# A change to a kernel

A Trainium2 kernel in raw Bass. Each change is traced through the code before it is run; then its result is given, and at the end why.

## The inputs

From the reference program:

~~~python
D_MODEL = 1024
BATCH = 1
SEQ = 2048
DEPTH = 1
DEC_BATCH = 8
DEC_SEQ = 1
PAST_LEN = 8192
PAGE_SIZE = 128
HEAD_DIM = 128
MIX_WIDTH = D_MODEL
GDN_HEADS = (MIX_WIDTH // 2) // HEAD_DIM
GDN_DK = HEAD_DIM
GDN_DV = HEAD_DIM
GDN_CONV = 4
GDN_CHUNK = 64
GDN_QK = GDN_HEADS * GDN_DK
GDN_V = GDN_HEADS * GDN_DV
GDN_CONV_CH = 2 * GDN_QK + GDN_V
DSA_HEADS = (MIX_WIDTH - GDN_V) // HEAD_DIM
DSA_KV_HEADS = 2
DSA_GROUP = DSA_HEADS // DSA_KV_HEADS
DSA_Q = DSA_HEADS * HEAD_DIM
DSA_KV = DSA_KV_HEADS * HEAD_DIM
IDX_HEADS = 8
IDX_DIM = 64
INDEX_W_SCALE = (IDX_HEADS * IDX_DIM) ** -0.5
TOPK_MAX = 256
Q_BLOCK = 128
NUM_BUCKETS = 32
MAX_DISTANCE = 128
D_FF = 2816
FFN_CONV = 3
EPS = 1e-6
_SPLIT_SIZES = (GDN_CONV_CH, GDN_V, GDN_HEADS, GDN_HEADS, DSA_Q, DSA_KV, DSA_KV, IDX_HEADS * IDX_DIM, IDX_DIM, IDX_HEADS)
D_IN = sum(_SPLIT_SIZES)
SPLIT_POINTS = tuple(int(p) for p in np.cumsum(_SPLIT_SIZES)[:-1])
kernel_name = 'hybrid_gdn_dsa_convffn_step'
~~~

The reference program's inputs, by name, type and shape:

~~~text
x_prompt: float32 [1, 2048, 1024]
x_sample: float32 [8, 1, 1024]
cache_k: float32 [1, 640, 128, 2, 128]
cache_v: float32 [1, 640, 128, 2, 128]
cache_idx_k: float32 [1, 640, 128, 64]
state_gdn: float32 [1, 8, 4, 128, 128]
state_gdn_conv: float32 [1, 8, 3, 1536]
state_ffn_conv: float32 [1, 8, 2, 5632]
page_table: int32 [8, 64]
rel_bias: float32 [32, 4]
norm_mix: float32 [1, 1024]
w_in: float32 [1, 1024, 3664]
gdn_conv_w: float32 [1, 4, 1536]
gdn_a_log: float32 [1, 4]
gdn_dt_bias: float32 [1, 4]
gdn_out_norm: float32 [1, 128]
q_norm: float32 [1, 128]
k_norm: float32 [1, 128]
w_out: float32 [1, 1024, 1024]
norm_ffn: float32 [1, 1024]
w_up: float32 [1, 1024, 5632]
ffn_conv_w: float32 [1, 3, 5632]
ffn_conv_b: float32 [1, 5632]
w_down: float32 [1, 2816, 1024]
~~~

## The kernel

This version passes the check below. Parts that the changes do not touch are left out, as marked.

~~~python
from contextlib import ExitStack, contextmanager
import itertools
import math
import numpy as np
import concourse.bass as bass
from concourse import mybir
F32 = mybir.dt.float32
F32R = mybir.dt.float32r
BF16 = mybir.dt.bfloat16
I32 = mybir.dt.int32
U32 = mybir.dt.uint32
ALU = mybir.AluOpType
# ... lines 13 to 15 left out
P = 128
SEQ, DEC, D = 2048, 8, 1024
KD = D // P
# ... lines 19 to 21 left out
TOK = SEQ + DEC
# ... lines 23 to 39 left out
FF = 2816
NF = FF // P
CONVW = CONV_CH // P
# ... lines 43 to 62 left out
        self.eng, self.sem, self.n, self.base, self.per = eng, sem, 0, 0, None
# ... lines 64 to 76 left out
class Ctx:
    def __init__(self, nc, stack, name):
        self.nc, self.stack, self.name, self.all = nc, stack, name, []
    def sb(self, name, shape, dt=F32):
        return self.stack.enter_context(self.nc.sbuf_tensor(f"{self.name}_{name}", shape, dt))
    def ps(self, name, shape, dt=F32):
        return self.stack.enter_context(self.nc.psum_tensor(f"{self.name}_p_{name}", shape, dt))
    def sem(self, name):
        s = self.stack.enter_context(self.nc.semaphore(f"{self.name}_{name}"))
        self.all.append(s)
        return s
# ... lines 88 to 111 left out
        block = open_block(nc, stack, c)
        @block.gpsimd
        def _(pool):
            pool.memset(K.ident[:, :], 0.0).then_inc(s_base, 1)
            pool.memset(K.ones[:, :], 1.0).then_inc(s_base, 1)
            pool.memset(K.below[:, :], BIG).then_inc(s_base, 1)
            pool.wait_ge(s_base, 4 + 3)
            pool.affine_select(out=K.ident[:, :], in_=K.ident[:, :], compare_op=ALU.not_equal, fill=1.0,
                               base=0, pattern=[[-1, P]], channel_multiplier=1)
            pool.affine_select(out=K.upto[:, :], in_=K.ones[:, :], compare_op=ALU.is_ge, fill=0.0,
                               base=0, pattern=[[1, P]], channel_multiplier=-1)
            pool.affine_select(out=K.before[:, :], in_=K.ones[:, :], compare_op=ALU.is_gt, fill=0.0,
                               base=0, pattern=[[1, P]], channel_multiplier=-1)
            pool.affine_select(out=K.after[:, :], in_=K.ones[:, :], compare_op=ALU.is_gt, fill=0.0,
                               base=0, pattern=[[-1, P]], channel_multiplier=1)
            pool.affine_select(out=K.below[:, :], in_=K.below[:, :], compare_op=ALU.is_ge, fill=-BIG,
                               base=384, pattern=[[-1, 896]], channel_multiplier=1).then_inc(s_rel, 1)
            pool.drain()
        @block.sync
        def _(sp):
            credit(sp, c)
            sp.dma_start(K.rb[:, :, :], rel_bias.rearrange("(o b) h -> o b h", o=1).broadcast_to([P, BUCKETS, QH]))\
              .then_inc(s_load, 16)
            sp.wait_ge(s_load, 4 + 16)
# ... lines 136 to 141 left out
        last = dve.tensor_scalar(K.near[:, h, :], ge, diff[:, 0, h:h + 1], None, ALU.mult)
# ... lines 143 to 150 left out
def project(nc, K, x_prompt, x_sample, norm_mix, w_in, k_norm, outs):
    RING = 4
    with phase(nc, "proj") as (c, stack):
# ... lines 154 to 167 left out
        s_w, s_gain, s_sum, s_mean, s_root, s_inv, s_norm, s_turn, s_ht, s_mm, s_out, s_span, s_step = (
# ... lines 169 to 173 left out
        block = open_block(nc, stack, c)
# ... lines 175 to 177 left out
        def _(sp):
            for t in range(TILES):
                if t == 1:
                    sp.dma_start(gain[:, :], norm_mix.rearrange("(k p) -> p k", p=P), allow_slow_non_contiguous=True).then_inc(s_gain, 16)
                if t == 2:
                    sp.dma_start(k_gain[:, :], k_norm.rearrange("(o d) -> o d", o=1).broadcast_to([P, HD])).then_inc(s_k_gain, 16)
                if t >= RING:
                    sp.wait_ge(s_turn, t - RING + 1)
                if t < NT:
                    sp.dma_start(x[t % RING][:, :], x_prompt[t * P:(t + 1) * P, :]).then_inc(s_load[t % RING], 16)
                else:
                    sp.dma_start(x[t % RING][0:DEC, :], x_sample).then_inc(s_load[t % RING], 16)
            for i in range(2):
                sp.dma_start(K.w_chan[i][:, :, :], rows[:, :, C_IQ + i * P:C_IQ + (i + 1) * P]).then_inc(K.s_w_chan[i], 16)
            sp.wait_ge(s_out, TILES)
            sp.dma_start(outs["s_idx"], K.small[0:DEC, NT, 2 * GH:2 * GH + ID]).then_inc(s_store, 16)
            sp.dma_start(outs["s_v"], K.v[0:DEC, NT, :]).then_inc(s_store, 16)
            sp.wait_ge(s_k_norm, TILES)
            sp.dma_start(outs["s_k"], K.k[0:DEC, NT, :]).then_inc(s_store, 16)
            sp.wait_ge(s_store, 16 * (3 + 5 * NT // 4))
        @block.gpsimd
        def _(pool):
            pool.iota(span[:, :], pattern=[[-1, 256]], base=P, channel_multiplier=1, allow_small_or_imprecise_dtypes=True).then_inc(s_span, 1)
            for t in range(TILES):
                pool.wait_ge(s_k_norm, t + 1)
                if t >= 2:
                    pool.wait_ge(s_k_turn, t - 1)
                pool.tensor_copy(st[t % 2][:, 0:KVH, :], K.k[:, t, :].rearrange("p (g d) -> p g d", g=KVH))
                for half in range(2):
                    last = pool.tensor_copy(st[t % 2][:, KVH, half * ID:(half + 1) * ID], K.small[:, t, 2 * GH:2 * GH + ID])
                last.then_inc(s_st, 1)
# ... lines 209 to 337 left out
def channels(nc, K, w_in, conv_w, conv_state, outs):
    WIDTH, BANKS = 412, 3
# ... lines 340 to 356 left out
    with phase(nc, "chan") as (c, stack):
        w = K.w_chan
        pre = [c.sb(f"pre{b}", [P, 3 + TOK]) for b in range(2)]
# ... lines 360 to 363 left out
        taps = c.sb("taps", [P, 4, CONVW])
        rows = c.sb("rows", [DEC * 3, CONV_CH])
        p_g = [c.ps(f"g{b}", [P, 512]) for b in range(BANKS)]
        p_x = c.ps("x", [P, 512])
        s_taps, s_zero, s_step, s_state, s_past = (c.sem(n) for n in ("taps", "zero", "step", "state", "past"))
        s_held, s_iqst = c.sems("held"), c.sems("iqst", IQS)
        s_mm, s_high, s_lo, s_evac, s_hist, s_conv, s_silu = (c.sem(n) for n in ("mm", "high", "lo", "evac", "hist", "conv", "silu"))
        s_old, s_kept, s_tail = (c.sem(n) for n in ("old", "kept", "tail"))
        s_w, s_st = K.s_w_chan, c.sems("st")
# ... lines 373 to 375 left out
        wv = w_in.rearrange("(k p) n -> p k n", p=P)
        block = open_block(nc, stack, c)
# ... lines 378 to 380 left out
        def _(sp):
            side = Beside(sel.sync(sp), sel.total())
            def load(n):
# ... lines 384 to 386 left out
                sp.dma_start(w[n % 2][:, :, :], wv[:, :, starts[what] + m * P:starts[what] + (m + 1) * P]).then_inc(s_w[n % 2], 16)
            for i in range(2):
                sp.dma_start(held[i], wv[:, :, C_IQ + (2 + i) * P:C_IQ + (3 + i) * P]).then_inc(s_held[i], 16)
            sp.dma_start(rows[:, :], conv_state).then_inc(s_past, 16)
# ... lines 391 to 393 left out
            for u in range(FROM):
                g, m = divmod(u, IQS)
                cols, at = plain(g), m * WIDTH
                keep = min(cols.stop, SEQ) - cols.start
# ... lines 398 to 423 left out
            sp.dma_start(outs["p_gconv"], rows[0:3, :]).then_inc(s_state, 16)
            sp.dma_start(outs["s_gconv"][:, 2, :], rows[3:3 + DEC, :]).then_inc(s_state, 16)
# ... lines 426 to 433 left out
        def _(pe):
# ... lines 435 to 446 left out
            for u in range(FROM):
                g, m = divmod(u, IQS)
                if g == 0:
                    pe.wait_ge(s_w[m] if m < 2 else s_held[m - 2], 16)
# ... lines 451 to 456 left out
            for n in range(IQS, CHUNKS):
                what, m = kind(n)
                pe.wait_ge(s_w[n % 2], n // 2 * 16)
                for idx in range(NG):
                    project(n * NG + idx, w[n % 2][:, :, :], cols_of(idx))
                    if what == "conv" and idx == 2:
# ... lines 463 to 466 left out
                        pe.transpose(p_x[0:3 + DEC, 0:P], pre[m % 2][:, SEQ:SEQ + 3 + DEC], K.ident[:, :]).then_inc(s_hist, 1)
            side.rest()
        @block.scalar
        def _(act):
            side = Beside(sel.scalar(act), sel.total())
            def take(n, idx):
# ... lines 473 to 476 left out
                if what == "conv":
# ... lines 478 to 482 left out
                    act.activation(pre[m % 2][:, 3 + cols.start:3 + cols.stop], src, ACT.Copy).then_inc(s_evac, 1)
# ... lines 484 to 488 left out
            for u in range(FROM):
                g, m = divmod(u, IQS)
                cols, at = plain(g), m * WIDTH
                keep = min(cols.stop, SEQ) - cols.start
# ... lines 493 to 499 left out
                act.activation(pre[0][:, at:at + keep].bitcast(F32R), src[:, 0:keep], ACT.Copy).then_inc(s_high, 1)
                if u == 3:
                    act.wait_ge(s_old, 1)
                    act.activation(past[:, :, :].rearrange("p v j -> p (v j)"), p_x[:, 0:CONVW * DEC * 3], ACT.Copy).then_inc(s_kept, 1)
            for n in range(IQS, CHUNKS):
                what, m = kind(n)
                for idx in range(NG):
                    side.until(share(n * NG + idx, KD))
                    take(n, idx)
                    if what == "conv" and idx == 4:
                        act.wait_ge(s_hist, m + 1)
                        act.activation(rows[0:3 + DEC, m * P:(m + 1) * P], p_x[0:3 + DEC, 0:P], ACT.Copy).then_inc(s_tail, 1)
# ... lines 512 to 517 left out
        def _(dve):
# ... lines 519 to 536 left out
            for u in range(FROM):
                g, m = divmod(u, IQS)
                cols, at = plain(g), m * WIDTH
                keep = min(cols.stop, SEQ) - cols.start
# ... lines 541 to 547 left out
            for b in range(2):
                dve.memset(pre[b][:, 0:3], 0.0).then_inc(s_zero, 1)
# ... lines 550 to 559 left out
class Events(dict):
    def __init__(self, c):
        super().__init__()
        self.c = c
    def __missing__(self, name):
        self[name] = self.c.sem(name)
        return self[name]
# ... lines 567 to 573 stand in the diff
            lands = Ctx(nc, landing, "mix")
            w = lands.sb("w", [P, KD, D])
            m = [lands.sb(f"m{b}", [P, KD, P]) for b in range(2)]
        wl, ml = c.sb("wl", [P, KD, D], F32R), two("ml", [P, KD, P], F32R)
        wh, mh, x = c.sb("wh", [P, KD, D], F32R), two("mh", [P, KD, P], F32R), two("x", [P, D])
        xn = c.sb("xn", [P, D])
        stat = two("stat", [P, 4])
        gain = c.sb("gain", [P, KD])
        p_y = [c.ps(f"y{b}", [P, 2, 512]) for b in range(2)]
        p_t = [c.ps(f"t{b}", [P, KD, P]) for b in range(2)]
        s_w = c.sems("w", KD)
# ... lines 585 to 591 stand in the diff
        @block.sync
        def _(sp):
            credit(sp, c)
            sp.dma_start(gain[:, :], norm_ffn.rearrange("(k p) -> p k", p=P), allow_slow_non_contiguous=True)\
              .then_inc(s_gain, 16)
            def load(j, b, n=P, rows_only=False):
                rows = ds(j * 256 + b * P, P) if n == P else slice(SEQ, TOK)
                if not rows_only:
                    sp.wait_ge(s_mm[b], 4 + j)
                    sp.dma_start(m[b][:, :, 0:n], K.d_mix[:, :, rows].rearrange("k p n -> p k n")).then_inc(s_m[b], 16)
                sp.wait_ge(s_norm[b], 4 + j)
                sp.wait_ge(s_st[b], 4 + j * 16)
                sp.dma_start(x[b][0:n, :], x_prompt[rows, :] if n == P else x_sample).then_inc(s_x[b], 16)
            def store(j, b, n=P):
                rows = ds(j * 256 + b * P, P) if n == P else slice(SEQ, TOK)
                sp.wait_ge(s_x2[b], 4 + j + 1)
# ... lines 608 to 613 stand in the diff
                    load(j + 1, b)
            store(LAST - 1, 0)
# ... lines 616 to 623 stand in the diff
                pe.wait_ge(s_ml[b], 4 + j + 1)
                pe.wait_ge(s_x2[b], 4 + j)
                for k in range(KD):
                    if first:
                        pe.wait_ge(s_wl, 4 + k + 1)
                    for i, (mp, wp) in enumerate(((mh, wh), (mh, wl), (ml, wh))):
                        for half in range(2):
                            last = pe.matmul(p_y[b][:, half, :], mp[b][:, k, :], wp[:, k, half * 512:(half + 1) * 512],
                                             start=(k == 0 and i == 0), stop=(k == KD - 1 and i == 2))
                last.then_inc(s_mm[b], 1)
            def turn(j, b):
                pe.wait_ge(s_norm[b], 4 + j + 1)
                pe.wait_ge(s_ht[b], 4 + j)
                for k in range(KD):
                    last = pe.transpose(p_t[b][:, k, :], xn[:, k * P:(k + 1) * P], K.ident[:, :])
                last.then_inc(s_turn, 1)
            multiply(0, 0, True)
            with pe.Fori(0, LAST) as j:
                multiply(j, 1)
                turn(j, 0)
                multiply(j + 1, 0)
                turn(j, 1)
            turn(LAST, 0)
        @block.scalar
        def _(act):
            for k in range(AHEAD, KD):
                act.dma_start(w[:, k, :], w_out[k * P:(k + 1) * P, :]).then_inc(s_w[k], 16)
            def split(j, b, n=P):
                act.wait_ge(s_m[b], 4 + j * 16 + b * 16)
                act.activation(mh[b][:, :, 0:n], m[b][:, :, 0:n], ACT.Copy).then_inc(s_mh[b], 1)
            def stats(j, b):
                act.wait_ge(s_x2[b], 4 + j + 1)
                act.wait_ge(s_turn, 4 + j * 2 + b)
# ... lines 657 to 660 left out
            act.activation(mh[0][:, :, :], K.m_first[:, :, :], ACT.Copy).then_inc(s_mh[0], 1)
            act.wait_ge(K.s_first_w, 16)
            for k in range(KD):
                if k >= AHEAD:
                    act.wait_ge(s_w[k], 4 + 16)
# ... lines 666 to 671 stand in the diff
                split(j + 1, 1)
                stats(j + 1, 0)
            split(LAST, 0, DEC)
            stats(LAST - 1, 1)
            stats(LAST, 0)
        @block.vector
        def _(dve):
            def lower(j, b, n=P):
                dve.wait_ge(s_mh[b], 4 + j + 1)
                dve.tensor_tensor(ml[b][:, :, 0:n], m[b][:, :, 0:n], mh[b][:, :, 0:n].bitcast(F32), ALU.subtract).then_inc(s_ml[b], 1)
# ... lines 682 to 692 left out
            def scale(j, b, n=P):
                dve.wait_ge(s_turn, 4 + j * 2 + b + 1)
# ... lines 695 to 697 left out
            dve.tensor_tensor(ml[0][:, :, :], K.m_first[:, :, :], mh[0][:, :, :].bitcast(F32), ALU.subtract).then_inc(s_ml[0], 1)
            for k in range(KD):
                dve.wait_ge(s_wh, 4 + k + 1)
                dve.tensor_tensor(wl[:, k, :], slab(k), wh[:, k, :].bitcast(F32), ALU.subtract).then_inc(s_wl, 1)
# ... lines 702 to 704 left out
            with dve.Fori(0, LAST - 1) as j:
# ... lines 706 to 710 left out
                scale(j, 1)
            lower(LAST, 0, DEC)
            norm(LAST - 1, 1)
            scale(LAST - 1, 0)
# ... lines 715 to 739 stand in the diff
        old = conv_state.rearrange("r (s m) -> r s m", s=2)
        block = open_block(nc, stack, c)
        @block.sync
        def _(sp):
            credit(sp, c)
# ... lines 745 to 763 stand in the diff
                for b in range(2):
                    store(j * 2 + b)
                    load(j * 2 + b + 2, b)
            store(NF - 2)
            store(NF - 1)
            for s in range(2):
                sp.wait_ge(s_conv[s], 4 + NF)
                o, cols = s * 32, slice(s * FF, (s + 1) * FF)
                sp.dma_start(outs["p_fconv"][:, cols], rows[o:o + 2, :]).then_inc(S["state"], 16)
                sp.dma_start(outs["s_fconv"][:, 1, cols], rows[o + 2:o + 2 + DEC, :]).then_inc(S["state"], 16)
            sp.dma_start(outs["s_fconv"][:, 0, :], conv_state.rearrange("(b j) n -> b j n", j=2)[:, 1, :])\
              .then_inc(S["state"], 16)
            sp.wait_ge(S["state"], 4 + 80)
# ... lines 777 to 783 stand in the diff
            def side(j, b, s):
                n = j * 2 + b
                pe.wait_ge(s_past[b], 4 + j * 16 + 16)
                pe.wait_ge(s_conv[s], 4 + n)
                pe.wait_ge(S["free"], 8 + n * 10 + s * 5 + 1)
                pe.transpose(p_x[s][:, 0, :], past[b][:, s, :], K.ident[:, :])
                lead = s * 32
                pe.transpose(p_x[s][0:lead + 2 + DEC, 1, :], pre[s][:, SEQ - lead:SEQ + 2 + DEC], K.ident[:, :])\
                  .then_inc(S["hist"], 1)
            def channel_pair(j, first=False):
# ... lines 794 to 810 stand in the diff
            channel_pair(0, True)
            with pe.Fori(1, NF // 2) as j:
                channel_pair(j)
# ... lines 814 to 820 stand in the diff
                cols = cols_of(ORDER[u])
                act.wait_ge(S["mm"], 4 + n * 10 + s * 5 + u + 1)
                act.activation(pre[s][:, 2 + cols.start:2 + cols.stop], p_g[u][:, 0:cols.stop - cols.start], ACT.Copy)\
                   .then_inc(S["free"], 1)
            def copies(n, last):
                for s in range(2):
                    act.wait_ge(s_conv[s], 4 + n)
                    act.wait_ge(S["hist"], 4 + n * 2 + s - 1)
                    for u in range(5):
                        take(n, s, u)
                        if s == 1 and u == 2:
                            act.wait_ge(s_conv[0], 4 + n + 1)
                            act.activation(acc[0][:, :], acc[0][:, :], ACT.Silu).then_inc(S["silu"], 1)
                    if not last:
                        split(n + 1, s)
# ... lines 836 to 857 stand in the diff
            def lower(u):
                cols = cols_of(ORDER[u])
                dve.wait_ge(S["parth"], 4 + u + 1)
# ... lines 861 to 868 stand in the diff
                lower(u)
            dve.wait_ge(S["tturn"], 4 + 1)
            dve.tensor_copy(taps[:, :, :, :].rearrange("p i s m -> p i (s m)"), p_taps[:, :, 0:2 * NF]).then_inc(S["taps"], 1)
            dve.wait_ge(S["taps"], 4 + 1)
            step = Steps(dve, S["step"])
            with dve.Fori(0, NF) as n:
                step.enter(n, 4, NF)
                for s in range(2):
                    tap = [taps[:, i, s, ds(n, 1)] for i in range(4)]
                    a, t, lead = acc[s][:, 0:SEQ], acc[s][:, SEQ:], s * 32
                    dve.wait_ge(S["free"], 8 + n * 10 + s * 5 + 5)
                    dve.wait_ge(S["hist"], 4 + n * 2 + s + 1)
                    if s == 0:
                        dve.wait_ge(S["res"], 4 + n)
                    else:
                        dve.wait_ge(s_st, 4 + n * 16)
                    dve.tensor_scalar(a, pre[s][:, 0:SEQ], tap[0], tap[3], ALU.mult, ALU.add)
# ... lines 886 to 894 left out
                dve.wait_ge(S["silu"], 4 + n + 1)
                dve.tensor_tensor(acc[1][:, :], acc[0][:, :], acc[1][:, :], ALU.mult).then_inc(S["res"], 1)
                step.leave()
def ffn_down(nc, K, w_down, outs):
    with phase(nc, "down") as (c, stack):
        H = D // 2
        CH = NF // 2
# ... lines 902 to 905 left out
        RING, BANKS = 3, 8
# ... lines 907 to 910 left out
        wh, wl = c.sb("wh", [P, NF, H], F32R), c.sb("wl", [P, NF, H], F32R)
# ... lines 912 to 915 left out
        s_w, s_next = c.sems("w", RING), c.sems("next", CH)
        s_a = c.sems("a", RING)
        s_x, s_st = c.sems("x", BANKS), c.sems("st", BANKS)
        s_wh, s_wl, s_ah, s_al, s_mm, s_y, s_sa, s_sah, s_sal = (
            c.sem(n) for n in ("wh", "wl", "ah", "al", "mm", "y", "sa", "sah", "sal"))
        block = open_block(nc, stack, c)
# ... lines 922 to 962 left out
        def _(act):
            rows = w_down.rearrange("(f p) n -> p f n", p=P)
            def fetch(k):
                if k >= RING:
                    act.wait_ge(s_wl, k - RING + 1)
                act.dma_start(w[k % RING][:, :, :], rows[:, 2 * k:2 * k + 2, 0:H]).then_inc(s_w[k % RING], 16)
            def weights(o, k):
                if o == 0:
                    act.wait_ge(s_w[k % RING], (k // RING + 1) * 16)
# ... lines 972 to 976 left out
                act.activation(wh[:, 2 * k:2 * k + 2, :], src, ACT.Copy).then_inc(s_wh, 1)
            def high(t):
# ... lines 979 to 981 left out
                act.activation(ah[t % RING][:, :, :], a[t % RING][:, :, :], ACT.Copy).then_inc(s_ah, 1)
# ... lines 983 to 985 left out
            for k in range(CH):
                weights(0, k)
                high(step_of(0, 0, k))
                if k == 0:
                    act.wait_ge(s_sa, 16)
                    act.activation(sah[:, :, :], sa[:, :, :], ACT.Copy).then_inc(s_sah, 1)
# ... lines 992 to 1001 left out
        def _(pool):
            for t in range(LAST):
                pool.wait_ge(s_ah, t + 1)
                if t >= RING:
                    pool.wait_ge(s_mm, t - RING + 1)
                pool.tensor_tensor(al[t % RING][:, :, :], a[t % RING][:, :, :], ah[t % RING][:, :, :].bitcast(F32), ALU.subtract)\
                    .then_inc(s_al, 1)
                if t == 0:
                    pool.wait_ge(s_sah, 1)
                    pool.tensor_tensor(sal[:, :, :], sa[:, :, :], sah[:, :, :].bitcast(F32), ALU.subtract).then_inc(s_sal, 1)
        @block.tensor
        def _(pe):
            for o in range(2):
                for g in range(NGRP):
                    for k in range(CH):
                        t = step_of(o, g, k)
                        b = t % RING
                        pe.wait_ge(s_al, t + 1)
                        if g == 0:
                            pe.wait_ge(s_wl, o * CH + k + 1)
                        for f in (2 * k, 2 * k + 1):
                            for i in tiles(o, g):
                                bank, m = p_y[i % BANKS], rows_of(i)[1]
                                if f == 0 and i >= BANKS:
                                    pe.wait_ge(s_y, i - BANKS + 1)
                                if m == DEC:
                                    if o == 0 and f == 0:
                                        pe.wait_ge(s_sal, 1)
                                    hi, lo = sah[:, f, :], sal[:, f, :]
                                else:
                                    q = (i % PER - 1) % TG
                                    hi, lo = ah[b][:, f % 2, q * P:(q + 1) * P], al[b][:, f % 2, q * P:(q + 1) * P]
                                pe.matmul(bank[0:m, :], hi, wh[:, f, :], start=(f == 0), stop=False)
                                pe.matmul(bank[0:m, :], hi, wl[:, f, :], start=False, stop=False)
                                last = pe.matmul(bank[0:m, :], lo, wh[:, f, :], start=False, stop=(f == NF - 1))
                        last.then_inc(s_mm, 1)
        @block.vector
        def _(dve):
            def low(o, k):
                dve.wait_ge(s_wh, o * CH + k + 1)
                src = w_next[:, 2 * k:2 * k + 2, :] if o else w[k % RING][:, :, :]
                dve.tensor_tensor(wl[:, 2 * k:2 * k + 2, :], src, wh[:, 2 * k:2 * k + 2, :].bitcast(F32), ALU.subtract).then_inc(s_wl, 1)
            def add(o, g):
                dve.wait_ge(s_mm, step_of(o, g, CH - 1) + 1)
                for i in tiles(o, g):
                    n = rows_of(i)[1]
                    dve.wait_ge(s_x[i % BANKS], (i // BANKS + 1) * 16)
                    dve.tensor_tensor(x[i % BANKS][0:n, :], p_y[i % BANKS][0:n, :], x[i % BANKS][0:n, :], ALU.add).then_inc(s_y, 1)
            for k in range(CH):
                low(0, k)
            for g in range(NGRP - 1):
                add(0, g)
            for k in range(CH - 3):
                low(1, k)
            add(0, NGRP - 1)
            for k in range(CH - 3, CH):
                low(1, k)
            for g in range(NGRP):
                add(1, g)
PAIRED = NT // 2
class Select:
    RING = 3
    def __init__(self, c, K, pairs, stored, count):
        self.c, self.K, self.pairs, self.stored, self.count_for = c, K, list(pairs), stored, count
        two = lambda name, shape, dt=F32: [c.sb(f"{name}{b}", shape, dt) for b in range(2)]
# ... lines 1067 to 1077 left out
        self.S = {n: c.sem(f"sel_{n}") for n in "score relu sum own tried signs step left".split()}
# ... lines 1079 to 1084 left out
        return sum(len(self.units(u)) for _, _, u in self.tiles() if u < t)
    def nth(self, t):
        return t - 2 * self.pairs[0]
    cols = staticmethod(lambda t, kc: slice(kc * 512, min(kc * 512 + 512, (t + 1) * P)))
# ... lines 1089 to 1103 left out
        S = self.S
# ... lines 1105 to 1122 left out
        S = self.S
# ... lines 1124 to 1140 left out
        S = self.S
# ... lines 1142 to 1161 left out
        K, S = self.K, self.S
        trial, other, miss, count, signs = self.trial, self.other, self.miss, self.count, self.signs
        step = Chain(dve, S["step"])
# ... lines 1165 to 1252 left out
        for _ in self.stream:
            pass
class Attention:
    RING, LAG, DEEP = 3, 2, 3
    W_S, W_T, W_E = 1.2, 1.2, 1.6
    def __init__(self, c, K, tiles):
        self.c, self.K, self.tiles = c, K, tiles
        self.NS = len(tiles) * QH
        most = (max(tiles) + 1) * P
        two = lambda name, shape, dt=F32: [c.sb(f"a_{name}{b}", shape, dt) for b in range(2)]
# ... lines 1263 to 1275 left out
        self.S = {n: c.sem(f"a_{n}") for n in ("gain sq mean root scale consts qg lg evac max exp turn copied pv took step").split()}
# ... lines 1277 to 1301 left out
        K, S = self.K, self.S
# ... lines 1303 to 1343 left out
        K, S = self.K, self.S
# ... lines 1345 to 1418 left out
        K, S = self.K, self.S
# ... lines 1420 to 1474 left out
        part = self.rq[:, t * QH:(t + 1) * QH]
# ... lines 1476 to 1478 left out
        part = self.rq[:, t * QH:(t + 1) * QH]
# ... lines 1480 to 1482 left out
        part = self.rq[:, t * QH:(t + 1) * QH]
# ... lines 1484 to 1487 left out
        K, S = self.K, self.S
        step = Chain(dve, S["step"])
# ... lines 1490 to 1521 left out
        S = self.S
# ... lines 1523 to 1541 left out
class Delta:
# ... lines 1543 to 1546 left out
    def __init__(self, c, K, out_gain, state_out):
        self.c, self.K, self.out_gain, self.state_out = c, K, out_gain, state_out
        two = lambda name, shape: [c.sb(f"{name}{b}", shape) for b in range(2)]
# ... lines 1550 to 1558 left out
        self.S = {n: c.sem(n) for n in ("gain zero gb sq ss sums root row er dif dec eup qd turnk kn kwd turnv vb back kh gram sys syst at "
                                        "first blank mask yv ycopy prod upd wt wtc vnew vnc kv kvo state osq mean oroot on outt res step").split()}
# ... lines 1561 to 1571 left out
    def turn(self, j, l, b):
# ... lines 1573 to 1578 left out
        S, N = self.S, self.N
# ... lines 1580 to 1611 left out
        K, S, A, B = self.K, self.S, self.A, self.B
# ... lines 1613 to 1727 left out
        S, A, B, st = self.S, self.A, self.B, self.st
# ... lines 1729 to 1788 left out
        K, S = self.K, self.S
# ... lines 1790 to 1836 left out
        K, S, A, B, st = self.K, self.S, self.A, self.B, self.st
        step = Chain(dve, S["step"], self.steps)
# ... lines 1839 to 1926 left out
                dve.tensor_tensor(self.kn[b][:, :, :], B[b][:, :, :], self.col(st[:, b, 16:20]), ALU.mult).then_inc(S["on"], 1)
# ... lines 1928 to 1939 left out
        self.c, self.K, self.a_log, self.dt_bias = c, K, a_log, dt_bias
# ... lines 1941 to 1944 left out
        self.S = {n: c.sem(f"g_{n}") for n in "load step abs exp one ln g cum cum_exp iota sig alog diff freed ready".split()}
# ... lines 1946 to 1953 left out
        K, S, flat, x, pos, e, bias = self.K, self.S, self.flat, self.x, self.pos, self.e, self.bias
        step = Chain(dve, S["step"])
# ... lines 1956 to 1981 left out
        K = self.K
# ... lines 1983 to 1989 left out
        K, S, flat = self.K, self.S, self.flat
# ... lines 1991 to 2002 left out
        K, S, flat = self.K, self.S, self.flat
# ... lines 2004 to 2008 left out
    def __init__(self, eng, sem, n=0):
        self.eng, self.sem, self.n = eng, sem, n
# ... lines 2011 to 2014 left out
class Sample:
# ... lines 2016 to 2025 left out
        self.c, self.K, self.ins, self.outs = c, K, ins, outs
# ... lines 2027 to 2054 left out
        self.S = {n: c.sem(f"s_{n}") for n in (
            "pid iq wd bd w wread turn copy score mul sum "
            "load state diag gates sq ss inv eg rs columns read vnew osq turned apart upd usum oss oinv ors mixed stored "
            "row total iota cut spread taken before left right box boxes spreadmm slots "
            "q asq ass ainv aroot newp newl lnread aturn acopy used maxed mturn mdiag mxb sub exp sums pv tot out outst step").split()}
# ... lines 2060 to 2062 left out
        self.part = [c.sb(f"part{b}", [P, 8, 2 * IH]) for b in range(2)]
# ... lines 2064 to 2074 left out
        self.parts = c.sb("parts", [P, 2, PAIRS], I32)
# ... lines 2076 to 2110 left out
    def sync(self, sp):
        K, S, outs = self.K, self.S, self.outs
# ... lines 2113 to 2119 left out
        for _ in range(2):
# ... lines 2121 to 2126 left out
        for _ in range(self.UNITS + 2):
# ... lines 2128 to 2132 left out
        for _ in range(self.RULE_STEPS):
# ... lines 2134 to 2141 left out
        for _ in range(self.ROUNDS + 2):
            yield self.W_SEARCH
        for _ in range(self.SLOT_STEPS):
            yield self.W_SLOT
        for _ in range(self.ATTEND_STEPS):
# ... lines 2147 to 2161 left out
        K, S = self.K, self.S
# ... lines 2163 to 2182 left out
        for _ in range(self.RULE_STEPS):
            yield self.W_RULE
        for _ in range(self.ROUNDS + 2):
            yield self.W_SEARCH
        for _ in range(self.SLOT_STEPS):
# ... lines 2188 to 2190 left out
        for src, buf, sem in ((ks, self.kg, K.s_k), (vs, self.vg, K.s_v)):
# ... lines 2192 to 2198 left out
        for _ in range(self.ATTEND_STEPS - 2 * QUARTERS):
# ... lines 2200 to 2208 left out
        for _ in range(2):
# ... lines 2210 to 2212 left out
        for _ in range(self.ROUNDS + 2):
            yield self.W_SEARCH
        for _ in range(self.SLOT_STEPS):
# ... lines 2216 to 2218 left out
        step = Chain(dve, self.S["step"])
# ... lines 2220 to 2226 left out
        K, S, bank = self.K, self.S, self.bank
# ... lines 2228 to 2233 left out
    def prepare_vector(self, dve, step):
        K, S, bank = self.K, self.S, self.bank
# ... lines 2236 to 2262 left out
        two = snew[:, :].rearrange("p (i q) -> p i q", q=2)
# ... lines 2264 to 2267 left out
        K, S, bank = self.K, self.S, self.bank
        for step in range(self.UNITS + 2):
# ... lines 2270 to 2293 left out
        S = self.S
# ... lines 2295 to 2302 left out
        S = self.S
        for step in range(self.UNITS + 2):
# ... lines 2305 to 2321 left out
        K, S, bank, R = self.K, self.S, self.bank, self.R
# ... lines 2323 to 2333 left out
        for part in range(self.READS):
# ... lines 2335 to 2359 left out
        S, R = self.S, self.R
# ... lines 2361 to 2368 left out
        for _ in range(8):
# ... lines 2370 to 2372 left out
        for _ in range(self.RULE_STEPS - 10):
            yield self.W_RULE
    def rule_vector(self, dve, step):
        K, S, bank, R = self.K, self.S, self.bank, self.R
# ... lines 2377 to 2392 left out
        step(dve.scalar_tensor_tensor(out=self.qn[:, :], in0=heads_of(0), scalar=HD ** -0.5, in1=flat(sq)[:, 0:R], op0=ALU.mult, op1=ALU.mult))
# ... lines 2394 to 2396 left out
        for _ in range(1 + self.READS):
# ... lines 2398 to 2426 left out
        step(dve.scalar_tensor_tensor(out=self.o[:, :], in0=self.o[:, :], scalar=self.out_gain[:, 0:1], in1=self.oinv[:, :], op0=ALU.mult, op1=ALU.mult))
# ... lines 2428 to 2430 left out
        K, S, bank = self.K, self.S, self.bank
# ... lines 2432 to 2441 left out
        K, S, bank = self.K, self.S, self.bank
# ... lines 2443 to 2494 left out
        K, S, bank = self.K, self.S, self.bank
# ... lines 2496 to 2498 left out
        for _ in range(3):
# ... lines 2500 to 2518 left out
    def slot_vector(self, dve, step):
        K, S, bank, VALS, HALF = self.K, self.S, self.bank, self.VALS, self.HALF
        wide = [P, PAIRS, PAGE]
        rank, ranki, ab, a, b, val, parts, page = self.rank, self.ranki, self.ab, self.a, self.b, self.val, self.parts, self.page
# ... lines 2523 to 2528 left out
        step(dve.scalar_tensor_tensor(out=page[:, :], in0=K.half[:, 1:2], scalar=-float(NPAGE), in1=page[:, :], op0=ALU.mult, op1=ALU.add))
# ... lines 2530 to 2539 left out
        step(dve.scalar_tensor_tensor(out=a[:, :, :], in0=ab[:, 0, :, :], scalar=1.0, in1=K.taken[:, :, :], op0=ALU.add, op1=ALU.mult))
# ... lines 2541 to 2670 left out
    def attend_vector(self, dve, step):
# ... lines 2672 to 2730 left out
        dve.tensor_tensor(pair(ln), pair(ln), pair(mx), ALU.subtract).then_inc(S["sub"], 1)
# ... lines 2732 to 2754 left out
def heads(nc, K, ins, outs):
    with phase(nc, "keys_of") as (c_kv, stack_kv):
# ... lines 2757 to 2759 left out
        K.s_raw, K.s_open = c_kv.sems("raw"), c_kv.sem("open")
# ... lines 2761 to 2769 left out
            def _(sp):
                gate.sync(sp)
                alongside(att.sync(sp, {-1: (0, 1), 6: (2,), 20: (3,)}), beside(sample.sync(sp)))
                att.finished(sp)
                sample.finished(sp)
            @block.tensor
            def _(pe):
                gate.tensor(pe)
                alongside(att.tensor(pe), beside(sample.tensor(pe)))
            @block.scalar
            def _(act):
                gate.scalar(act)
                alongside(att.scalar(act), beside(sample.scalar(act)))
            @block.gpsimd
            def _(pool):
                gate.gpsimd(pool)
                sample.begin(pool)
                alongside(att.gpsimd(pool), beside(sample.gpsimd(pool)))
            @block.vector
            def _(dve):
                gate.vector(dve)
                dve.wait_ge(gate.S["ready"], 1)
                alongside(att.vector(dve), beside(sample.vector(dve)))
        K.w_first, K.m_first = K.on_right("w_first", [P, AHEAD, D]), K.on_right("m_first", [P, KD, P])
        with phase(nc, "mid") as (c, stack):
# ... lines 2795 to 2800 left out
            def _(sp):
                sp.sem_inc(K.s_open, 1)
                def ahead():
                    sp.wait_ge(att2.s_st[LATE.index(0) % 2], 16)
                    sp.dma_start(K.m_first[:, :, :], K.d_mix[:, :, 0:P].rearrange("k p n -> p k n")).then_inc(K.s_first_m, 16)
                    sp.dma_start(K.w_first[:, :, :], K.w_mix.rearrange("(k p) n -> p k n", p=P)[:, 0:AHEAD, :]).then_inc(K.s_first_w, 16)
                rule.sync(sp, beside2(att2.sync(sp, {})), pairs, ahead)
                att2.finished(sp)
            @block.tensor
            def _(pe):
                pe.wait_ge(K.s_open, 1)
                rule.tensor(pe, beside2(att2.tensor(pe)), pairs)
            @block.scalar
            def _(act):
                act.wait_ge(K.s_open, 1)
                rule.scalar(act, beside2(att2.scalar(act)), pairs)
            @block.gpsimd
            def _(pool):
                pool.wait_ge(K.s_open, 1)
                rule.gpsimd(pool, beside2(att2.gpsimd(pool)), pairs)
            @block.vector
            def _(dve):
                dve.wait_ge(K.s_open, 1)
                rule.vector(dve, beside2(att2.vector(dve)), pairs)
        stack_kv.callback(lambda: clear_all(nc, c_kv))
def build(nc, ins, outs):
    K = Held()
    def scratch(name, shape, dt=F32):
        return nc.dram_tensor(f"scratch_{name}", shape, dt, kind="Internal").ap()
# ... lines 2830 to 2838 left out
    with ExitStack() as held:
        def keep(name, shape, dt=F32, stack=held):
            return stack.enter_context(nc.sbuf_tensor(name, shape, dt))
# ... lines 2842 to 2844 left out
        K.s_w_chan = [held.enter_context(nc.semaphore(f"w_chan{b}")) for b in range(2)]
# ... lines 2846 to 2849 left out
        with ExitStack() as mixer:
# ... lines 2851 to 2858 left out
            with ExitStack() as hidden:
# ... lines 2860 to 2863 left out
                with ExitStack() as early:
                    K.k, K.v = (keep(name, [P, TILES, KVH * HD], F32, early) for name in ("k", "v"))
                    K.kt = keep("kt", [P, KVH, SEQ], F32, early)
                    project(nc, K, ins["x_prompt"].rearrange("b t d -> (b t) d"), ins["x_sample"].rearrange("b t d -> (b t) d"),
                            ins["norm_mix"].rearrange("l d -> (l d)"), w_in, ins["k_norm"].rearrange("l d -> (l d)"), outs)
                channels(nc, K, w_in, ins["gdn_conv_w"].rearrange("l j n -> (l j) n"),
                         ins["state_gdn_conv"].rearrange("l b j n -> (l b j) n"), outs)
            with ExitStack() as rule:
                per_token = lambda name: keep(name, [P, TILES, GH], F32, rule)
                K.g, K.beta, K.decay_sum = per_token("g"), per_token("beta"), per_token("gc")
                K.kdec, K.bexp, K.glast = per_token("kdec"), per_token("bexp"), per_token("glast")
                K.join, K.join_t = keep("join", [P, LEVELS, P], F32, rule), keep("join_t", [P, LEVELS, P], F32, rule)
                K.state = keep("state", [P, GH, HD], F32, rule)
                K.q_gain = ins["q_norm"].rearrange("l (p o) -> (l p) o", o=1)
                K.taken, K.new_taken = keep("taken", [P, PAIRS, PAGE], F32, rule), keep("new_taken", [P, PAIRS], F32, rule)
                K.half, K.halves = keep("half", [P, 2], F32, rule), keep("halves", [P, P], F32, rule)
                K.page_before = keep("page_before", [P, P], F32, rule)
                K.row, K.dist = keep("row", [P, QUARTERS, PAIRS], I32, rule), keep("dist", [P, QUARTERS, PAIRS], F32, rule)
                K.empty = keep("empty", [P, QUARTERS, PAIRS], F32, rule)
                heads(nc, K, ins, outs)
        with ExitStack() as hidden:
# ... lines 2885 to 2896 stand in the diff
_OUTS = [("y_prompt", (1, SEQ, D)), ("y_sample", (DEC, 1, D)),
         ("p_k", (1, 1, SEQ, KVH, HD)), ("p_v", (1, 1, SEQ, KVH, HD)), ("p_idx", (1, 1, SEQ, ID)),
         ("p_gdn", (1, 1, GH, HD, HD)), ("p_gconv", (1, 1, 3, CONV_CH)), ("p_fconv", (1, 1, 2, 2 * FF)),
         ("s_k", (1, DEC, 1, KVH, HD)), ("s_v", (1, DEC, 1, KVH, HD)), ("s_idx", (1, DEC, 1, ID)),
         ("s_gdn", (1, DEC, GH, HD, HD)), ("s_gconv", (1, DEC, 3, CONV_CH)), ("s_fconv", (1, DEC, 2, 2 * FF))]
_FLAT = {"y_prompt": "a t d -> (a t) d", "y_sample": "b t d -> (b t) d",
# ... lines 2903 to 2906 left out
_INS = ["x_prompt", "x_sample", "cache_k", "cache_v", "cache_idx_k", "state_gdn", "state_gdn_conv",
        "state_ffn_conv", "page_table", "rel_bias", "norm_mix", "w_in", "gdn_conv_w", "gdn_a_log", "gdn_dt_bias",
        "gdn_out_norm", "q_norm", "k_norm", "w_out", "norm_ffn", "w_up", "ffn_conv_w", "ffn_conv_b", "w_down"]
def kernel(**inputs):
# ... lines 2911 to 2913 left out
    arrays, ins, outs = {}, {}, {}
    for name in _INS:
        a = np.ascontiguousarray(inputs[name])
        arrays[f"in_{name}"] = a
        ins[name] = nc.dram_tensor(f"in_{name}", a.shape, mybir.dt.from_np(a.dtype), kind="ExternalInput").ap()
    for name, shape in _OUTS:
        outs[name] = nc.dram_tensor(f"out_{name}", shape, F32, kind="ExternalOutput").ap().rearrange(_FLAT[name])
# ... lines 2921 to 2923 left out
~~~

## The check

Each version is built for the chip and then run in the instruction-level simulator with its race detector on. The run must end, and the outputs must be finite and agree with the reference within bounds. A version can fail by a data race, a semaphore race, a deadlock, NaN or inf, wrong values, a read of memory that it has not written, or a refusal by the build. The simulator fills memory that was never written with NaN and refuses most reads of bytes that still belong to an earlier tile.

## Change 1, to the kernel above

~~~diff
--- before.py
+++ after.py
@@ -567,7 +567,7 @@
 PAIRS = DEC // 2
 SIDE = 16
 QUARTERS = 4
-def mix(nc, K, x_prompt, x_sample, w_out, norm_ffn):
+def mix(nc, K, x_prompt, x_sample, w_out, norm_ffn, w_up, up_conv_w, up_conv_b):
     with phase(nc, "mix") as (c, stack):
         two = lambda name, shape, dt=F32: [c.sb(f"{name}{b}", shape, dt) for b in range(2)]
         with ExitStack() as landing:
@@ -585,7 +585,8 @@
         s_gain, s_wh, s_wl = c.sem("gain"), c.sem("wh"), c.sem("wl")
         s_m, s_mh, s_ml, s_x, s_mm, s_x2, s_sum, s_mean, s_root, s_inv, s_norm, s_ht, s_st = (
             c.sems(n) for n in "m mh ml x mm two sum mean root inv norm ht st".split())
-        s_turn = c.sem("turn")
+        s_turn, s_up_w, s_up_wh, s_up_wl, s_up_slab = (c.sem(n) for n in "turn up_w up_wh up_wl up_slab".split())
+        up_rows = w_up.rearrange("(k p) n -> p k n", p=P)
         block = open_block(nc, stack, c)
         LAST = NT // 2
         slab = lambda k: K.w_first[:, k, :] if k < AHEAD else w[:, k, :]
@@ -608,6 +609,12 @@
                 sp.dma_start(K.d_x2[rows, :], x[b][0:n, :]).then_inc(s_st[b], 16)
             load(0, 0, rows_only=True)
             load(0, 1)
+            for s in range(2):
+                sp.dma_start(K.up_w[s][:, :, :], up_rows[:, :, s * FF:s * FF + P]).then_inc(s_up_w, 16)
+            sp.wait_ge(s_up_slab, 4 + 1)
+            for i in range(3):
+                sp.dma_start(K.up_slab[0:2 * NF, i, :], up_conv_w[i, :].rearrange("(m p) -> m p", p=P)).then_inc(s_up_slab, 16)
+            sp.dma_start(K.up_slab[0:2 * NF, 3, :], up_conv_b.rearrange("(m p) -> m p", p=P)).then_inc(s_up_slab, 16)
             with sp.Fori(0, LAST - 1) as j:
                 for b in range(2):
                     store(j, b)
@@ -616,8 +623,15 @@
             load(LAST, 0, DEC)
             store(LAST - 1, 1)
             store(LAST, 0, DEC)
+            sp.wait_ge(s_up_slab, 4 + 65)
             sp.wait_ge(s_st[0], 4 + (LAST + 1) * 16)
             sp.wait_ge(s_st[1], 4 + LAST * 16)
+        @block.gpsimd
+        def _(pool):
+            pool.memset(K.up_slab[:, :, :], 0.0).then_inc(s_up_slab, 1)
+            for s in range(2):
+                pool.wait_ge(s_up_wh, 4 + s + 1)
+                pool.tensor_tensor(K.up_wl[s][:, :, :], K.up_w[s][:, :, :], K.up_wh[s][:, :, :].bitcast(F32), ALU.subtract).then_inc(s_up_wl, 1)
         @block.tensor
         def _(pe):
             def multiply(j, b, first=False):
@@ -666,6 +680,9 @@
                 act.activation(wh[:, k, :], slab(k), ACT.Copy).then_inc(s_wh, 1)
             split(0, 1)
             stats(0, 0)
+            act.wait_ge(s_up_w, 4 + 32)
+            for s in range(2):
+                act.activation(K.up_wh[s][:, :, :], K.up_w[s][:, :, :], ACT.Copy).then_inc(s_up_wh, 1)
             with act.Fori(0, LAST - 1) as j:
                 split(j + 1, 0)
                 stats(j, 1)
@@ -715,25 +732,23 @@
             norm(LAST, 0)
             scale(LAST - 1, 1)
             scale(LAST, 0, DEC)
-def ffn_up(nc, K, w_up, conv_w, conv_b, conv_state, outs):
+def ffn_up(nc, K, w_up, conv_state, outs):
     PAST = DEC * 2
     WIDTH = 412
     ORDER = (4, 0, 1, 2, 3)
     cols_of = lambda g: slice(g * WIDTH, min((g + 1) * WIDTH, TOK))
     with phase(nc, "up") as (c, stack):
         two = lambda name, shape, dt=F32: [c.sb(f"{name}{b}", shape, dt) for b in range(2)]
-        w = two("w", [P, KD, P])
-        wh, wl = two("wh", [P, KD, P], F32R), two("wl", [P, KD, P], F32R)
+        w, wh, wl, slab = K.up_w, K.up_wh, K.up_wl, K.up_slab
         pre = two("pre", [P, 2 + TOK])
         acc = two("acc", [P, TOK])
         past = two("past", [P, 2, P])
         rows = c.sb("rows", [42, FF])
-        slab = c.sb("slab", [P, 4, P])
         taps = c.sb("taps", [P, 4, 2, NF])
         p_g = [c.ps(f"g{g}", [P, 512]) for g in range(5)]
         p_x = [c.ps(f"x{s}", [P, 2, P]) for s in range(2)]
         p_taps = c.ps("taps", [P, 4, P])
-        S = {n: c.sem(n) for n in ("parth partl slab zero tturn taps mm free hist step silu res state").split()}
+        S = {n: c.sem(n) for n in ("parth partl zero tturn taps mm free hist step silu res state").split()}
         s_w, s_past, s_st = c.sems("w"), c.sems("past"), c.sem("st")
         s_wh, s_wl, s_conv = c.sems("wh"), c.sems("wl"), c.sems("conv")
         wv = w_up.rearrange("(k p) n -> p k n", p=P)
@@ -745,19 +760,14 @@
             sp.sem_inc(S["free"], 4)
             def load(n, b):
                 for s in range(2):
-                    sp.wait_ge(s_wl[s], 4 + n)
+                    sp.wait_ge(s_wl[s], 4 + n - 1)
                     sp.dma_start(w[s][:, :, :], wv[:, :, ds(n * P + s * FF, P)]).then_inc(s_w[s], 16)
                 sp.wait_ge(S["hist"], 4 + n * 2 - 2)
                 sp.dma_start(past[b][0:PAST, :, :], old[:, :, ds(n * P, P)]).then_inc(s_past[b], 16)
             def store(n):
                 sp.wait_ge(S["res"], 4 + n + 1)
                 sp.dma_start(K.d_act[ds(n, 1), :, :].rearrange("o p n -> (o p) n"), acc[1][:, :]).then_inc(s_st, 16)
-            sp.wait_ge(S["zero"], 4 + 4)
-            for s in range(2):
-                sp.dma_start(w[s][:, :, :], wv[:, :, s * FF:s * FF + P]).then_inc(s_w[s], 16)
-            for i in range(3):
-                sp.dma_start(slab[0:2 * NF, i, :], conv_w[i, :].rearrange("(m p) -> m p", p=P)).then_inc(S["slab"], 16)
-            sp.dma_start(slab[0:2 * NF, 3, :], conv_b.rearrange("(m p) -> m p", p=P)).then_inc(S["slab"], 16)
+            sp.wait_ge(S["zero"], 4 + 3)
             sp.dma_start(past[0][0:PAST, :, :], old[:, :, 0:P]).then_inc(s_past[0], 16)
             load(1, 1)
             with sp.Fori(0, NF // 2 - 1) as j:
@@ -777,7 +787,6 @@
             sp.wait_ge(s_st, 4 + NF * 16)
         @block.tensor
         def _(pe):
-            pe.wait_ge(S["slab"], 4 + 64)
             for i in range(4):
                 last = pe.transpose(p_taps[:, i, :], slab[:, i, :], K.ident[:, :])
             last.then_inc(S["tturn"], 1)
@@ -794,17 +803,23 @@
                 for b in range(2):
                     n = j * 2 + b
                     for s in range(2):
-                        pe.wait_ge(s_wl[s], 4 + n + 1)
+                        pe.wait_ge(s_wl[s], 4 + n)
                         parts = ((wh, K.ht), (wh, K.hl), (wl, K.ht))
                         for u, g in enumerate(ORDER):
                             cols = cols_of(g)
+                            pe.wait_ge(S["free"], 8 + n * 10 + s * 5 + u - 4)
+                            out = p_g[u][:, 0:cols.stop - cols.start]
                             if first and b == 0 and s == 0:
-                                pe.wait_ge(S["partl"], 4 + u + 1)
-                            pe.wait_ge(S["free"], 8 + n * 10 + s * 5 + u - 4)
-                            for k in range(KD):
-                                for m, (wp, hp) in enumerate(parts):
-                                    last = pe.matmul(p_g[u][:, 0:cols.stop - cols.start], wp[s][:, k, :], hp[:, k, cols],
-                                                     start=(k == 0 and m == 0), stop=(k == KD - 1 and m == 2))
+                                for m, (wp, hp) in enumerate(((wh, K.ht), (wl, K.ht), (wh, K.hl))):
+                                    pe.wait_ge(S["partl" if m == 2 else "parth"], 4 + u + 1)
+                                    for k in range(KD):
+                                        last = pe.matmul(out, wp[s][:, k, :], hp[:, k, cols],
+                                                         start=(k == 0 and m == 0), stop=(k == KD - 1 and m == 2))
+                            else:
+                                for k in range(KD):
+                                    for m, (wp, hp) in enumerate(parts):
+                                        last = pe.matmul(out, wp[s][:, k, :], hp[:, k, cols],
+                                                         start=(k == 0 and m == 0), stop=(k == KD - 1 and m == 2))
                             last.then_inc(S["mm"], 1)
                             if u == 2:
                                 side(j, b, s)
@@ -814,7 +829,7 @@
         @block.scalar
         def _(act):
             def split(n, s):
-                act.wait_ge(s_w[s], 4 + n * 16 + 16)
+                act.wait_ge(s_w[s], 4 + n * 16)
                 act.wait_ge(S["mm"], 4 + (n - 1) * 10 + s * 5 + 5)
                 act.activation(wh[s][:, :, :], w[s][:, :, :], ACT.Copy).then_inc(s_wh[s], 1)
             def take(n, s, u):
@@ -836,22 +851,17 @@
             def part(u):
                 cols = cols_of(ORDER[u])
                 act.activation(K.ht[:, :, cols], K.h_full[:, :, cols], ACT.Copy).then_inc(S["parth"], 1)
-            part(0)
-            for s in range(2):
-                act.wait_ge(s_w[s], 4 + 16)
-                act.activation(wh[s][:, :, :], w[s][:, :, :], ACT.Copy).then_inc(s_wh[s], 1)
-                part(1 + s)
-            part(3)
-            part(4)
-            act.wait_ge(S["zero"], 4 + 4)
+            for u in range(5):
+                part(u)
+            act.wait_ge(S["zero"], 4 + 3)
             with act.Fori(0, NF - 1) as n:
                 copies(n, False)
             copies(NF - 1, True)
         @block.gpsimd
         def _(pool):
-            with pool.Fori(0, NF) as n:
+            with pool.Fori(1, NF) as n:
                 for s in range(2):
-                    pool.wait_ge(s_wh[s], 4 + n + 1)
+                    pool.wait_ge(s_wh[s], 4 + n)
                     pool.tensor_tensor(wl[s][:, :, :], w[s][:, :, :], wh[s][:, :, :].bitcast(F32), ALU.subtract).then_inc(s_wl[s], 1)
         @block.vector
         def _(dve):
@@ -861,8 +871,8 @@
                 dve.tensor_tensor(K.hl[:, :, cols], K.h_full[:, :, cols], K.ht[:, :, cols].bitcast(F32), ALU.subtract)\
                    .then_inc(S["partl"], 1)
             for s in range(2):
-                dve.memset(pre[s][:, 0:2], 0.0)
-            dve.memset(slab[:, :, :], 0.0).then_inc(S["zero"], 2)
+                last = dve.memset(pre[s][:, 0:2], 0.0)
+            last.then_inc(S["zero"], 1)
             for b in range(2):
                 dve.memset(past[b][:, :, :], 0.0).then_inc(S["zero"], 1)
             for u in range(5):
@@ -2885,12 +2895,16 @@
             with ExitStack() as whole:
                 K.h_full = keep("ht_full", [P, KD, TOK], F32, whole)
             K.hl = keep("ht_low", [P, KD, TOK], F32R, hidden)
+            K.up_w = [keep(f"up_w{s}", [P, KD, P], F32, hidden) for s in range(2)]
+            K.up_wh, K.up_wl = ([keep(f"up_w{n}{s}", [P, KD, P], F32R, hidden) for s in range(2)] for n in "hl")
+            K.up_slab = keep("up_slab", [P, 4, P], F32, hidden)
+            w_up = ins["w_up"].rearrange("l k n -> (l k) n")
             mix(nc, K, ins["x_prompt"].rearrange("b t d -> (b t) d"), ins["x_sample"].rearrange("b t d -> (b t) d"),
-                K.w_mix, ins["norm_ffn"].rearrange("l d -> (l d)"))
+                K.w_mix, ins["norm_ffn"].rearrange("l d -> (l d)"), w_up, ins["ffn_conv_w"].rearrange("l j n -> (l j) n"),
+                ins["ffn_conv_b"].rearrange("l n -> (l n)"))
             right.close()
             K.ht = keep("ht_high", [P, KD, TOK], F32R, hidden)
-            ffn_up(nc, K, ins["w_up"].rearrange("l k n -> (l k) n"), ins["ffn_conv_w"].rearrange("l j n -> (l j) n"),
-                   ins["ffn_conv_b"].rearrange("l n -> (l n)"), ins["state_ffn_conv"].rearrange("l b j n -> (l b j) n"), outs)
+            ffn_up(nc, K, w_up, ins["state_ffn_conv"].rearrange("l b j n -> (l b j) n"), outs)
         ffn_down(nc, K, ins["w_down"].rearrange("l f n -> (l f) n"), outs)
 class Held:
     pass
~~~

### Trace

**1. Hunks in order.**
- `mix` gains `w_up`, `up_conv_w`, `up_conv_b`.
- New semaphores `s_up_w`, `s_up_wh`, `s_up_wl`, `s_up_slab`; view `up_rows`.
- mix SP: two DMAs into `K.up_w[s]`, a wait on `s_up_slab`, four DMAs into `K.up_slab`.
- mix SP end wait `4 + 65`; new gpsimd block: memset of the slab, subtract into `K.up_wl[s]`.
- mix ACT: wait `s_up_w`, two copies into `K.up_wh[s]`.
- `ffn_up`: `w, wh, wl, slab` become `K.up_*`; `S["slab"]` dropped.
- up SP: `s_wl` wait `n - 1`; first weight and slab loads removed; `zero` wait 3.
- up PE: slab wait removed; `s_wl` wait `4 + n`; first group reordered, waiting on `parth`/`partl`.
- up ACT: `s_w` wait `n * 16`; first split removed; `zero` wait 3.
- up POOL: loop from 1, `s_wh` wait `4 + n`.
- up DVE: slab memset removed; `zero` +1 on the last `pre` memset.
- `build`: seven new SBUF tensors on `hidden`, before `mix`.

**2. Base credit.** The waits carry `4 +`, and both SP blocks begin with `credit(sp, c)`. The new semaphores come from `c.sem`, which appends to `c.all`, and are made before `open_block`. The bodies of `credit` and `open_block` are left out. Can the POOL memset's increment land before the credit and meet a wait early? `s_up_slab` reaches 5 only with both the 4 and the 1, in either order. No early pass.

**3. `s_up_slab`.** Memset gives 5; SP waits `4 + 1`, then issues four DMAs of 16: 5 + 64 = 69 = `4 + 65`. The final wait needs all four. The memset is ordered before the DMAs by the first wait. DMAs write partitions 0..43 (`2 * NF` = 44) of `[P, 4, P]`; 44..127 hold zeros. Source `up_conv_w[i, :]` has 5632 = 44 × 128 elements. The four destinations are disjoint.

**4. `s_up_w`.** Two DMAs share one semaphore. The Trainium skill, DMA: Bandwidth & Descriptors, warns that with two DMAs in flight on one semaphore an intermediate count can be filled by the later one. The only wait is `act.wait_ge(s_up_w, 4 + 32)`, the full sum, so both have landed. Columns 0..127 and 2816..2943 lie within 5632.

**5. `up_wh`, `up_wl` in mix.** ACT raises `s_up_wh` to 5, 6; POOL waits 5, 6. POOL's read of `K.up_w[s]` follows the DMA through ACT's wait and then the copy's increment. All three operands are SBUF, so GpSimd may touch them; the output is F32R and `in1` is bitcast to F32. POOL neighbours: memset on the slab, two subtracts on different `s`, with no shared bytes. ACT neighbours `stats(0, 0)` and `split(1, 0)` do not name `K.up_wh` in their printed lines.

**6. Deadlock in mix?** SP's new wait depends on the POOL memset, which is POOL's first instruction and waits on nothing. ACT's new wait depends on DMAs issued after `load(0, 1)`, whose waits at j = 0 are `4 + 0`, met by the credit. No cycle forms.

**7. Crossing the phase boundary.** Nothing waits on `s_up_wl`. In `ffn_up` at n = 0, PE waits `s_wl[s] >= 4`, which the credit meets, then reads `wl[s]`; the slab transposes have no wait at all. Ordering rests on the end of the mix block. The slab DMAs are completed inside mix by `4 + 65`; the ACT copies are completed by POOL's waits. The last POOL subtract is followed by no wait and no `pool.drain()`, whereas the constants block ends its POOL stream with `pool.drain()`. On the other side, DVE's final `scale(LAST, 0, DEC)` closes mix, and `part(0)` reads `K.h_full` with no printed wait, so some completion at the boundary exists for compute results; whether it covers POOL, and whether a semaphore clear is ordered after the unwaited `s_up_wl` increment, lies in `phase` and `open_block`, which are left out. This stays open.

**8. `s_w[s]` in up.** Loads are now n = 1..21: `load(1, 1)`, then j = 0..9 gives 2..21. After load n the value is 4 + 16n. `split(n, s)` waits `4 + n * 16`: n = 1 → 20, n = 10 → 164, n = 21 → 340. Exact.

**9. `s_wh`, `s_wl` in up.** `copies(n, False)` for n = 0..20 splits 1..21, so `s_wh[s]` = 4 + n after split n. POOL n = 1..21 waits 5..25 and leaves `s_wl[s]` = 4 + n. PE at n waits `4 + n`: 4, 5, … 25. Counts match to the last trip.

**10. Overwrite of `w[s]`.** `load(n)` waits `4 + n - 1`: n = 1 → 4, free, the readers of block 0 having been in mix; n = 2 → 5, POOL's subtract for block 1, itself after ACT's copy of block 1; n = 21 → 24. In the loop `n` is a register expression and the value stays at or above 5. `load(1)` overwrites `w[s]`, which mix's POOL subtract read: again the boundary of step 7.

**11. Overwrite of `wh`, `wl`.** `split(n, s)` waits `mm >= 4 + (n-1)*10 + s*5 + 5`: n = 1, s = 0 → 9, all five groups of (0, 0) done. POOL's write of `wl` follows that split, so PE's reads of the old `wl` are complete. POOL's read of the old `wh` precedes `load(n)`, which `split(n)` waits for.

**12. `S["zero"]`.** Increments 1 + 1 + 1 = 3, waits `4 + 3` need all. Previously 2 + 1 + 1. The memset of `pre[0][:, 0:2]` had no increment of its own before and has none now; it precedes the signalling memset on DVE, and the Trainium skill, PSUM — Partial Sum Buffer, states that the VectorE queue is strict FIFO and that engine-attached updates fire on completion. `past` DMAs follow the wait.

**13. Reordered first group.** For u = 0..4, m = 0 and 1 read `K.ht[:, k, cols_of(ORDER[u])]` after `parth >= 4 + u + 1`; `part(u)` writes exactly those columns, in order 0..4. m = 2 reads `K.hl` after `partl >= 4 + u + 1` from `lower(u)`. `start` is on (k 0, m 0), the first issued; `stop` on (7, 2), the last. Twenty-four matmuls, one group per bank `p_g[u]`, widths 408 (1648..2056) and 412, under 512. The same three products are summed. The `free` wait merely moved ahead: 8 + u − 4 = 4..8, against 4 + 4 credited.

**14. Removed waits.** `pe.wait_ge(S["slab"], …)` formerly put PE after the credit and the zero memsets. Within up, the transposes write `p_taps` and read `slab`, `K.ident`. `side` reads `past[b]` after `s_past[b]`, whose DMA follows the `zero` wait, so the zeroed partitions 16..127 stay ordered. `tturn` is met only with credit plus one.

**15. Space and aliasing.** New per partition: 6 × 4 KiB + 2 KiB = 26 KiB, live through mix; up drops the same 26 KiB. Printed mix tensors: `wl` 32, `wh` 32, `ml` 8, `mh` 8, `x` 8, `xn` 4 = 92 KiB. `K.hl` is 8 × 2056 × 4 = 65,792 B. `K.h_full` was released before `K.hl`, and `w`, `m` live in a closed `landing` stack, so bytes are shared by design. If `K.hl` takes the released `h_full` bytes, the `K.up_*` tensors follow it and are disjoint; 92 + 64.3 + 26 ≈ 182 KiB, plus `w_first`, `m_first` and constants of unknown size. So the total cannot be formed; the limit near 208 KiB is not shown to be crossed.

**16. Weighing.** Every printed count closes. No fault is certain. Possible, by order met: no space in mix at build; then a race on `K.up_wl` across the boundary. The riskiest new access is PE's read of `wl[s]` at n = 0, whose producer is ordered on its inputs by `pool.wait_ge(s_up_wh, 4 + s + 1)` and on its output only by the block end. The slab read is closed by `sp.wait_ge(s_up_slab, 4 + 65)`. A pass is expected.

Verdict before the run: it passes the check (chance of passing: 66 in 100).

### Result

The version failed with a semaphore race.

~~~text
SemaphoreRace: DVE (I-23363) waits for semaphore $209 up_parth >= 5, which can be met by Activation (I-23232) (incremented it to 1), SP (I-21982) (incremented it to 5) and also by Activation (I-23232) (incremented it to 1), Activation (I-23233) (incremented it to 6), Activation (I-23234) (incremented it to 7), Activation (I-23235) (incremented it to 8), Activation (I-23236) (incremented it to 9): on hardware the wait may pass after either.
~~~

## Trying a fix

DVE's wait in `lower(0)` for `up_parth >= 5` is meant to count SP's credit of 4 and Activation's first `part`. Activation's five `part(u)` increments also total 5 without the credit. Before the change, `act.wait_ge(s_w[s], 4 + 16)` stood after `part(0)` and ordered the rest behind SP; the new `for u in range(5)` loop lost it. PE lost `s_wl >= 5` likewise: at u = 1 its `free >= 5` can count the first credit plus `take(0, 0, 0)`, without `sp.sem_inc(S["free"], 4)`. A repair must order both behind SP's opening increments. `s_past[0] >= 20` does so, since its DMA follows them; waiting before `part(0)` also carries the order through `parth` to PE. `zero` alone says nothing of the extra `free` credit.

~~~diff
--- before.py
+++ after.py
@@ -852,4 +852,5 @@
                 cols = cols_of(ORDER[u])
                 act.activation(K.ht[:, :, cols], K.h_full[:, :, cols], ACT.Copy).then_inc(S["parth"], 1)
+            act.wait_ge(s_past[0], 4 + 16)
             for u in range(5):
                 part(u)
~~~

Every `parth` increment now follows SP's credits and the extra 4 on `free`, so five parts cannot stand in for the credit, and the first `take` cannot stand in for the second `free` increment. The past DMA waits only for DVE's leading memsets, so no cycle forms. Its 16 plus the credit make exactly 20, and no space is added. What remains is the left-out boundary after POOL's last subtract in `mix`, or another credit race; a pass is likelier. Chance of passing: 84 in 100.

The patched version passed the check.

The run confirms that the reported race is gone and the build still fits; it tests neither the `free` argument alone nor the version on a chip. All five copies now wait for the first `past` DMA, more order than `parth` needs, so their overlap with that load is given up. The early weight loads stay. By the code, the same wait between `part(0)` and `part(1)` would restore the old order for `parth`, and every `take` would still follow the extra 4 on `free`; so PE itself need not be ordered behind SP's opening increments, as the try asked. That placement was not run.

## Why change 1 failed

The settled rule for a wait for at least a count decides this: an increment that the wait did not count is safe if it is ordered after the wait, or after the increments counted, and races if it is after neither and can, alone or with others, stand in for one that the wait counted. Before the change a weight DMA that SP issued after the credit stood behind the ACT wait, so only `part(0)` could come first.

Likely only the checker objects. Both sets contain `part(0)`, the writer of the columns that `lower(0)` reads. Waits of 6 to 9 cannot pass without the credit, and the Trainium skill, PSUM — Partial Sum Buffer, states that the ScalarE queue is strict FIFO.

The trace in hindsight. Step 2 asked the right question, whether an increment can "land before the credit", but only for `s_up_slab` in `mix`. Step 14, "Removed waits", named `pe.wait_ge(S["slab"], …)` alone and never visited the deleted `act.wait_ge(s_w[s], 4 + 16)`, which step 1 had folded into "first split removed". Step 13 read `parth >= 4 + u + 1` as if the 4 were already in place, and it took the "4 + 4 credited" on `free` the same way.

Step 16's "Every printed count closes" was therefore false, and so was its "No fault is certain"; the counts in steps 3 and 8 to 12 recount correctly.

The two risks that step 16 ranked were not met. The kernel built, and the patched version keeps the unwaited `s_up_wl` increment and the read of `wl[s]` at n = 0 without complaint from the checker, which settles nothing about the chip.

To carry over. Where semaphores get a base credit from SP at the start of a block and a change deletes a wait at the head of another engine's stream, count the increments that the engine can now make before the credit. If they reach the lowest threshold waited on, here 5 against 4 + 1, and the waiting engine is not itself already ordered behind the credit, the wait has two ways to pass. Where the credit comes in two increments, as on `free`, count also what reaches the threshold together with the first one alone.
